# A change to a kernel

A Trainium2 kernel in raw Bass. Each change is traced through the code before it is run; then its result is given, and at the end why.

## The inputs

From the reference program:

~~~python
D_MODEL = 1024
BATCH = 1
SEQ = 256
DEPTH = 1
HEAD_DIM = 64
N_HEADS_FOX = 8
N_HEADS_DIL = 8
D_FOX = N_HEADS_FOX * HEAD_DIM
D_DIL = N_HEADS_DIL * HEAD_DIM
D_MIX = D_FOX + D_DIL
D_PROJ = 3 * D_FOX + 3 * D_DIL + N_HEADS_FOX
DIL_PATTERNS = ((128, 1), (512, 4), (2048, 16))
BLOCK = 128
ROPE_THETA = 10000.0
N_GROUPS = 4
EXPERTS_PER_GROUP = 8
N_EXPERTS = N_GROUPS * EXPERTS_PER_GROUP
TOP_K_INNER = 2
D_EXPERT = 512
EPS = 1e-6
NEG = -1e30
FORGET_BIAS_INIT = 3.0
DEPTH_2 = 2
GRID_W = 64
CTX_LEN = 256
N_DIFF_HEADS = 6
DIFF_HEAD_DIM = 64
DIFF_V_DIM = 2 * DIFF_HEAD_DIM
N_FOURIER_GROUPS = 4
FOURIER_GROUP_DIM = 64
ATTN_QK_W = N_DIFF_HEADS * 2 * DIFF_HEAD_DIM
ATTN_V_W = N_DIFF_HEADS * DIFF_V_DIM
FOURIER_W = N_FOURIER_GROUPS * FOURIER_GROUP_DIM
EVEN_IN_W = 2 * ATTN_QK_W + ATTN_V_W + FOURIER_W
EVEN_MIX_W = ATTN_V_W + FOURIER_W
CONV_K = 3
N_EXPERTS_2 = 16
EC_CAPACITY_FACTOR = 2
D_EXPERT_2 = 1024
ROPE_BASE = 10000.0
Q_BLOCK = 128
N_ODD = DEPTH_2 // 2
def setup_inputs(seed=0):
    out = dict(first_inputs(seed))
    for name, value in second_inputs(seed + 1).items():
        if name != "x":
            out[name + "_2"] = value
    return out
def setup_inputs(seed=0):
    import zlib
    import numpy as np
    out = dict(_drawn_inputs(seed))
    spreads = {}
    factors = {'q_norm_fox': 4.823,
     'k_norm_fox': 3.163,
     'q_norm_dil': 2.936,
     'k_norm_dil': 3.381,
     'out_norm_fox': 2.724,
     'out_norm_dil': 3.616,
     'b_router_group': 8.0,
     'b_router_expert': 4.656,
     'norm_mix_2': 5.848,
     'norm_ffn_2': 6.842,
     'attn_q_norm_2': 8.0,
     'attn_k_norm_2': 8.0,
     'lam_q1_2': 3.204,
     'lam_k1_2': 3.01,
     'lam_q2_2': 4.155,
     'lam_k2_2': 3.607,
     'attn_subln_2': 8.0}
    for name, (base, spread) in spreads.items():
        noise = np.random.default_rng([zlib.crc32(name.encode()), seed]).standard_normal(out[name].shape)
        drawn = base * np.exp(spread * noise) if base else spread * noise
        out[name] = __import__('jax').numpy.asarray(drawn.astype(out[name].dtype))
    for name, factor in factors.items():
        out[name] = (out[name] * factor).astype(out[name].dtype)
    return out
~~~

## The kernel

This version passes the check below. Parts that the changes do not touch are left out, as marked.

~~~python
from contextlib import ExitStack
import numpy as np
import concourse.bass as bass
from concourse import mybir
F32 = mybir.dt.float32
I32 = mybir.dt.int32
ALU = mybir.AluOpType
ACT = mybir.ActivationFunctionType
AX = mybir.AxisListType
P = 128
S = 256
T = S // P
D = 1024
KD = D // P
NC = 512
HD = 64
EPS = 1e-6
NEG = -1e30
SLOTS = 6
C = 32
E1, E2 = 32, 16
EP = 16
# ... lines 23 to 28 left out
        self.nf, self.nd, self.per = nf, nd, 2 * nf + nd
        self.arrived, self.done = arrived, done
        self.first, self.done0, self.k0 = first, done0, k0
        self.scale, self.shift, self.gate = scale, shift, gate
# ... lines 33 to 49 left out
    nf = HD // 4
# ... lines 51 to 69 left out
    at, cols = {}, 0
    for name, a in parts.items():
        at[name] = (cols, a.shape[1])
        cols += a.shape[1]
    return at, np.concatenate([a.astype(np.float32) for a in parts.values()], 1)
CONST_AT, CONST = constants()
COLS = ["norm_mix", "norm_ffn", "out_norm", "norm_mix0", "norm_mix1", "norm_ffn0", "norm_ffn1", "subln", "c", "c_ctx",
        "b00", "b01", "b03", "b04", "b10", "b11", "b13", "b14", "conv0", "conv1", "conv2", "b_forget"]
ROWS = ["q_fox", "k_fox", "q_dil", "k_dil", "q_att", "k_att", "lam_q1", "lam_k1", "lam_q2", "lam_k2", "b_router"]
ROW_W = [HD] * 10 + [G1 + E1]
ROW_AT = dict(zip(ROWS, np.cumsum([0] + ROW_W[:-1]).tolist()))
SH_M, SC_M, G_M, SH_F, SC_F, G_F = range(6)
W_IN_COLS = {"qa": 0, "ka": 512, "va": 1024, "qb": 1536, "kb": 2048, "vb": 2560}
CHUNKS1 = ["qa", "ka", "qb", "kb", "va", "vb"]
def plan_items():
    items, at = [], {}
# ... lines 86 to 102 stand in the diff
    items += [("moe",)] * (6 * E2)
    at["proj3"] = len(items)
# ... lines 105 to 110 left out
def transformer_blocks(nc, x, ctx_in, w_in, w_out, w_gate, w_up, w_down, ada_w, ada_b, attn_w_in, attn_w_out,
                       conv_w_in, conv_w_out, moe_w_gate, moe_w_up, moe_w_down, router, const_in, cols_in, rows_in, out,
                       stop=None):
    items, ITEM = plan_items()
    stack = ExitStack()
    with stack:
        def sb(name, shape, dt=F32):
            return stack.enter_context(nc.sbuf_tensor(name, shape, dt))
        def sem(name):
            return stack.enter_context(nc.semaphore(name))
        bank = [stack.enter_context(nc.psum_tensor(f"bank{i}", [P, NC], F32)) for i in range(8)]
        ring = [sb(f"ring{i}", [P, KD, NC]) for i in range(SLOTS)]
        cb = sb("cb", [P, CONST.shape[1]])
        cols = sb("cols", [P, len(COLS), KD])
        rows = sb("rows", [P, sum(ROW_W)])
        router_sb = sb("router_sb", [P, KD, G1 + E1 + 2 * E2 + 8])
        h = sb("h", [P, T, D])
        xn = sb("xn", [P, T, D])
        hT = sb("hT", [P, KD, S])
        gate_rows = sb("gate_rows", [P, 2, 2, D])
        mod = sb("mod", [P, 2, 4, KD])
        mod_ctx = sb("mod_ctx", [P, 2, KD])
        condT = sb("condT", [P, KD, 32])
        zero_col = sb("zero_col", [P, 1])
        minus_half = sb("minus_half", [P, 8])
        small = sb("small", [P, 256])
        flag = sb("flag", [P, 1], I32)
        arena = sb("arena", [P, ARENA])
        arena_at = [0]
        def carve(*shape, at=None):
            n = int(np.prod(shape))
            if at is not None:
                arena_at[0] = at
            a = arena[:, arena_at[0]:arena_at[0] + n]
            arena_at[0] += n
            assert arena_at[0] <= ARENA, arena_at[0]
            if len(shape) == 2:
                return a.rearrange("p (a b) -> p a b", b=shape[1])
            if len(shape) == 3:
                return a.rearrange("p (a b c) -> p a b c", b=shape[1], c=shape[2])
            return a
# ... lines 152 to 154 left out
        def row(name, n=HD):
# ... lines 156 to 158 left out
        ident = const("ident")
# ... lines 160 to 169 left out
        x_loaded, const_loaded, ctx_loaded = sem("x_loaded"), sem("const_loaded"), sem("ctx_loaded")
        dve_chain, act_chain, pool_chain = sem("dve_chain"), sem("act_chain"), sem("pool_chain")
        chain_at = {"dve": 0, "act": 0, "pool": 0}
        def dve_step(ins):
            chain_at["dve"] += 1
            ins.then_inc(dve_chain, 1)
            nc.vector.wait_ge(dve_chain, chain_at["dve"])
        sums_ready, roots_done = sem("sums_ready"), sem("roots_done")
        chain_at["sums"] = chain_at["roots"] = 0
        def rooted(ins, sums, n):
            dve_step(ins)
            chain_at["sums"] += 1
            nc.vector.tensor_scalar(sums, sums, n * EPS, None, ALU.add).then_inc(sums_ready, 1)
            nc.vector.wait_ge(roots_done, chain_at["sums"])
        def root_pool(dst, src):
            chain_at["roots"] += 1
            nc.gpsimd.wait_ge(sums_ready, chain_at["roots"])
            nc.gpsimd.tensor_tensor(dst, src, minus_half[:, 0:src.shape[1]], ALU.pow).then_inc(roots_done, 1)
        def pool_step(ins):
# ... lines 189 to 223 stand in the diff
                pe.wait_ge(s, v)
            for kp in range(4):
                n = 2 * i + kp // 2
                if n:
                    pe.wait_ge(hT_dve if kp % 2 else hT_act, n)
                for kk in range(2):
                    for t in range(T):
                        last = nc.tensor.transpose(TR[kp % 2][:, kk * S + t * P:kk * S + (t + 1) * P],
                                                   xn[:, t, 2 * kp + kk::KD], ident)
                last.then_inc(tr_done, 1)
        def tr_act(i, dst, scale, shift):
            for kp in (0, 2):
                nc.scalar.wait_ge(tr_done, 4 * i + kp + 1)
                for kk in range(2):
                    k = 2 * kp + kk
                    bias = zero_col[:, 0:1] if shift is None else shift[:, k:k + 1]
                    last = nc.scalar.activation(dst[:, k, :], TR[0][:, kk * S:(kk + 1) * S], ACT.Identity, bias=bias,
                                                scale=scale[:, k:k + 1])
                last.then_inc(hT_act, 1)
        def tr_dve(i, dst, scale, shift):
            for kp in (1, 3):
                nc.vector.wait_ge(tr_done, 4 * i + kp + 1)
                for kk in range(2):
                    k = 2 * kp + kk
                    bias = zero_col[:, 0:1] if shift is None else shift[:, k:k + 1]
                    last = nc.vector.tensor_scalar(dst[:, k, :], TR[1][:, kk * S:(kk + 1) * S], scale[:, k:k + 1], bias,
                                                   ALU.mult, ALU.add)
                last.then_inc(hT_dve, 1)
        def hT_ready(i):
            return [(hT_act, 2 * (i + 1)), (hT_dve, 2 * (i + 1))]
# ... lines 254 to 264 stand in the diff
                i = ITEM["ada", s] + n
                wait_item(pe, i)
                for kk in range(KD):
                    j = kk % 4
                    last = nc.tensor.matmul(AB[n][32 * j:32 * j + 32, :], condT[:, kk, :], ring[i % SLOTS][:, kk, :],
                                            start=(kk < 4), stop=(kk >= 4))
                last.then_inc(item_done, 1)
        def ada_rows_act(s):
            if s:
                nc.scalar.wait_ge(ada_sums, s)
            for n in range(2):
                nc.scalar.wait_ge(item_done, done_at[ITEM["ada", s] + n])
                nc.scalar.activation(ada_R[:, n * NC:(n + 1) * NC], AB[n][:, :], ACT.Copy).then_inc(ada_rows, 1)
        def ada_sum_pe(s):
            pe = nc.tensor
            pe.wait_ge(ada_rows, 2 * (s + 1))
            if s % 6 in (G_M, G_F):
                for n in range(2):
                    last = nc.tensor.matmul(AB[n][:, :], const("row0"), ada_R[:, n * NC:(n + 1) * NC], start=True, stop=True)
            else:
                for k in range(KD):
                    last = nc.tensor.matmul(AB[0][:, 2 * k:2 * k + 2], ada_R[:, k::KD], const("rows"), start=True, stop=True)
            last.then_inc(ada_sums, 1)
# ... lines 288 to 308 left out
        def heads(name, units, sq, qn, tmp, first_ready):
# ... lines 310 to 421 left out
            def put_act(u):
# ... lines 423 to 427 left out
                for a, m, dst in un["put"]:
# ... lines 429 to 435 stand in the diff
            pe = nc.tensor
            for s, v in ready:
# ... lines 438 to 446 left out
        def out_dve(o, gate):
            dve = nc.vector
            for n in range(2):
                dve.wait_ge(item_done, done_at[ITEM["out", o] + n])
                sl = slice(n * NC, (n + 1) * NC)
                for t in range(T):
                    src = bank[2 * n + t][:, :]
                    if gate is not None:
                        dve_step(nc.vector.tensor_tensor(out_scaled[:, :], src, gate[:, sl], ALU.mult))
                        src = out_scaled[:, :]
# ... lines 457 to 462 stand in the diff
        bias1 = carve(8, S)
        bias0 = hT[:, 0:4, :].rearrange("p a b -> p (a b)").rearrange("p (h k) -> p h k", k=P)
# ... lines 465 to 467 left out
        sp, pr, pt = (a for a in (carve(2, S, at=temps_at), carve(2, S), carve(2, S)))
# ... lines 469 to 485 left out
        fg_mm, fg_z, fg_ln, fg_c = sem("fg_mm"), sem("fg_z"), sem("fg_ln"), sem("fg_c")
# ... lines 487 to 600 left out
        def out1_act(g):
# ... lines 602 to 605 left out
            nc.scalar.activation(sq_junk[:, :], xn[:, t, br * NC:(br + 1) * NC], ACT.Square,
                                 accum_out=small[:, 104 + g:105 + g]).then_inc(at_q, 1)
        def out1_norm_dve(g):
# ... lines 609 to 614 left out
            nc.vector.tensor_scalar(sl, sl, r, float(NC) ** 0.5, ALU.mult, ALU.mult).then_inc(at_n, 1)
        def out1_pool(g):
            root_pool(small[:, 108 + g:109 + g], small[:, 104 + g:105 + g])
        LAST1 = len(att1) - 1
# ... lines 619 to 648 stand in the diff
            pe = nc.tensor
            pe.wait_ge(const_loaded, 16 * 4)
            tr_pe(0, [(xn_done, 2)])
            forget_pe()
            for what, i in steps1():
# ... lines 654 to 661 stand in the diff
                elif what == "tr":
                    h1["tr_pe"](i)
# ... lines 664 to 671 left out
            tr_pe(1, [(at_n, 4)])
# ... lines 673 to 679 stand in the diff
                if what == "proj":
# ... lines 681 to 687 left out
                elif what == "out":
# ... lines 689 to 695 stand in the diff
                if what == "proj":
# ... lines 697 to 709 left out
                    out1_norm_dve(i)
# ... lines 711 to 717 stand in the diff
                out1_pool(g)
        arena_at[0] = 0
        xgT = carve(KD, EP * C)
        sel = carve(T, EP * C)
# ... lines 722 to 797 left out
            nc.tensor.matmul(R[:, 0:E1], const("before"), one_a[:, 0, :], start=True, stop=True)
            nc.tensor.matmul(R[:, E1:2 * E1], const("ones"), one_a[:, 0, :], start=True, stop=False)
            nc.tensor.matmul(R[:, E1:2 * E1], const("before"), one_a[:, 1, :], start=False, stop=True)
# ... lines 801 to 856 left out
        def wait_moe_done(eng, M, i, r, k):
# ... lines 858 to 879 stand in the diff
            e0 = EP * half
            for t in range(T):
                last = v.tensor_tensor(four(sel[:, t, :]), iota, rankm[:, t, e0:e0 + EP].unsqueeze(2).broadcast_to([P, EP, C]),
                                       ALU.is_equal)
            last.then_inc(M.sel, 1)
            v.wait_ge(M.sel, k + 1)
            for t in range(T):
# ... lines 887 to 896 stand in the diff
            pe.wait_ge(M.xs, nth(e + 1, 1, r, k))
            for hf in range(M.nf):
# ... lines 899 to 1046 left out
        def expert_pool(M, k, e, r):
            pool = nc.gpsimd
            b = e % 2
            at = (r * (2 * C)) + e * C
            if e >= 2:
                wait_moe_done(pool, M, place_up(M, e - 2, M.nf - 1, 1), r, k)
            nc.gpsimd.nop(nofuse=True)
            nc.gpsimd.tensor_copy(xs[:, b * KD:(b + 1) * KD, :], xgT[:, :, bass.ds(at, C)]).then_inc(M.xs, 1)
            if e >= 2:
                pool.wait_ge(M.w_turned, nth(e - 1, 1, r, k))
            nc.gpsimd.nop(nofuse=True)
            for t in range(T):
# ... lines 1059 to 1092 stand in the diff
                slot = (M.first + i) % SLOTS
                nc.sync.dma_start(ring[slot][:, :, :].rearrange("p a b -> p (a b)").rearrange("p (k n) -> p k n", n=rows_.shape[2]),
# ... lines 1095 to 1121 left out
        M1 = Mixture(kind1, 1, 1, *main, ITEM["moe", 0], done_at[ITEM["moe", 0]] - 1, 0, col("norm_ffn"), None, None)
        MX = Mixture(kind1, 1, 1, [sem(f"more_arrived{i}") for i in range(SLOTS)], sem("more_item_done"), 0, 0, 2, col("norm_ffn"), None, None)
        shifted = sem("slots_shifted")
        def more_passes(eng, one_pass, at_end=None):
            eng.wait_ge(flag_done, 1)
            passes = eng.value_load(flag[0:1, 0:1], min_val=0, max_val=PC)
            with eng.If(passes > 0):
                with eng.Fori(0, passes) as p:
                    for half in range(2):
                        one_pass(p, (p * 2) + (2 + half), half)
                if at_end:
                    eng.wait_ge(MX.y_added, (passes * (2 * 4 * EP)) + 2 * 4 * EP)
                    eng.nop(nofuse=True)
# ... lines 1135 to 1144 left out
        M2 = [Mixture(kind2, 2, 2, *main, ITEM["moe", 1 + l], done_at[ITEM["moe", 1 + l]] - 1, l, mod[:, l, 3, :], mod[:, l, 2, :],
                      gate_rows[:, l, 1, :]) for l in range(2)]
        NH2 = 6
# ... lines 1148 to 1150 left out
        arena_at[0] = 0
        qT2, kT2 = carve(NH2, S), carve(NH2, 2 * S)
# ... lines 1153 to 1155 left out
        ctxT = carve(KD, S)
        temps2_at = arena_at[0]
        sq2, qn2, tmp2 = carve(2, NC), carve(2, NC), carve(NC)
        ctx_rows = carve(T, D, at=v_at)
        fT = carve(2, S, at=ctx_at)
        fCS = carve(T, NC, at=temps2_at)
        pr2 = carve(4, NC, at=ctx_at)
        mixw, mixT = carve(2, NC), carve(2, NC)
# ... lines 1164 to 1167 left out
        units2 = []
        for n in range(5):
# ... lines 1170 to 1182 left out
            for t in range(T):
# ... lines 1184 to 1188 left out
                elif n == 2:
                    un.update(gains=[(8, k_row)], put=[(0, 4, block(kT2[:, 2:6, :], T + t))])
                else:
# ... lines 1192 to 1198 stand in the diff
            pe = nc.tensor
            i = ITEM["proj2"] + 4
# ... lines 1201 to 1235 left out
        a2_s, a2_m, a2_e, a2_r, a2_p, a2_w = (sem("a2_" + n) for n in ("scores", "max", "exp", "recip", "first", "mixed"))
        a2_t, a2_c, a2_v, a2_o, a2_q, a2_n = (sem("a2_" + n) for n in ("turned", "copied", "values", "out", "outsq", "normed"))
        att2 = [(t, hd) for t in range(T) for hd in range(NH2)]
        negm2, lsum2, neglam = small[:, 160:184], small[:, 184:208], small[:, 208:209]
        r2 = small[:, 212:216]
# ... lines 1241 to 1253 left out
        def lambda_act():
            nc.scalar.wait_ge(lam_dot, 1)
            nc.scalar.activation(small[:, 216:218], small[:, 216:218], ACT.Exp).then_inc(lam_exp, 1)
        def scores2_pe(u):
            pe = nc.tensor
            t, hd = att2[u]
            if u == 0:
                pe.wait_ge(fy_c, 1)
                for s_, v in h2["done"]:
# ... lines 1263 to 1284 stand in the diff
            r = r2[:, 2 * (u % 2):2 * (u % 2) + 2]
# ... lines 1286 to 1298 stand in the diff
            v.wait_ge(a2_r, u + 1)
            v.scalar_tensor_tensor(mixw[:, u % 2, :], pr2[:, 2 * (u % 2) + 1, :], r2[:, 2 * (u % 2) + 1:2 * (u % 2) + 2],
                                   mixw[:, u % 2, :], ALU.mult, ALU.add).then_inc(a2_w, 1)
# ... lines 1302 to 1317 stand in the diff
            pe.wait_ge(a2_c, u + 1)
# ... lines 1319 to 1337 left out
        L2 = len(att2) - 1
        def steps2():
            for u in range(NU2):
                yield "proj", u
                if u >= 2:
                    yield "tr", u - 2
# ... lines 1344 to 1363 stand in the diff
                elif what == "fourier":
# ... lines 1365 to 1367 left out
                elif what == "turn":
# ... lines 1369 to 1385 stand in the diff
                elif what == "fourier":
# ... lines 1387 to 1423 stand in the diff
        conv = carve(KD, S)
        mix3 = carve(KD, S)
        c_copied, z_done, cv_done, mix_done = sem("c_copied"), sem("z_done"), sem("conv_done"), sem("mix_done")
        def odd_banks(i):
            return [bank[2 * (i % 3)], bank[2 * (i % 3) + 1]]
        def odd_pe():
# ... lines 1430 to 1433 left out
            for i in range(6):
# ... lines 1435 to 1447 left out
                                                start=(k == 0), stop=(k == KD - 1))
# ... lines 1449 to 1455 stand in the diff
                nc.scalar.wait_ge(item_done, done_at[ITEM["proj3"] + i])
                if n:
                    nc.scalar.wait_ge(z_done, 4)
# ... lines 1459 to 1467 stand in the diff
            for n in range(2):
# ... lines 1469 to 1475 left out
                for j in range(3):
                    for b in range(4):
# ... lines 1478 to 1481 left out
                        else:
                            ins = v.scalar_tensor_tensor(conv[:, c, :], zp[:, c, j:j + S], w, conv[:, c, :], ALU.mult, ALU.add)
# ... lines 1484 to 1491 left out
        stored = sem("stored")
        block = stack.enter_context(nc.Block())
# ... lines 1494 to 1499 stand in the diff
                for i in range(a, b):
                    what = items[i]
                    if i >= SLOTS:
                        sp.wait_ge(*released[i - SLOTS])
                    src, c = (ada_w[what[1]], what[2]) if what[0] == "ada" else (big[what[0]], what[1])
# ... lines 1505 to 1522 left out
            sp.wait_ge(M2[1].y_added, 8 * EP)
            sp.dma_start(out[0].rearrange("(t p) d -> p t d", p=P), h[:, :, :]).then_inc(stored, 16)
            sp.wait_ge(stored, 16)
        @block.gpsimd
        def _(pool):
            nc.gpsimd.memset(zero_col[:, :], 0.0)
# ... lines 1529 to 1571 stand in the diff
        @block.vector
        def _(dve):
            dve.wait_ge(setup_done, 1)
            dve.wait_ge(const_loaded, 16 * 4)
# ... lines 1576 to 1594 stand in the diff
        @block.tensor
# ... lines 1596 to 1636 left out
    router = [a["w_router_group"][0], a["w_router_expert"][0].transpose(1, 0, 2).reshape(D, E1),
              a["router_w_2"][0], a["router_w_2"][1], a["w_in"][0][:, 6 * NC:]]
# ... lines 1639 to 1652 left out
~~~

## The check

Each version is built for the chip and then run in the instruction-level simulator with its race detector on. The run must end, and the outputs must be finite and agree with the reference within bounds. A version can fail by a data race, a semaphore race, a deadlock, NaN or inf, wrong values, a read of memory that it has not written, or a refusal by the build. The simulator fills memory that was never written with NaN and refuses most reads of bytes that still belong to an earlier tile.

## Change 1, to the kernel above

~~~diff
--- before.py
+++ after.py
@@ -86,17 +86,18 @@
     for c, name in enumerate(CHUNKS1):
         at["proj1", c] = len(items)
         items.append(("w_in", W_IN_COLS[name]))
+    for c in range(6):
         at["ada", c] = len(items)
         items += [("ada", 0, c * D + n * NC) for n in range(2)]
-    for c in range(6):
-        at["ada", 6 + c] = len(items)
-        items += [("ada", 1, c * D + n * NC) for n in range(2)]
     at["out", 0] = len(items)
     items += [("w_out", n * NC) for n in range(2)]
     at["moe", 0] = len(items)
     items += [("moe",)] * (3 * E1)
     at["proj2"] = len(items)
     items += [("attn_w_in", n * NC) for n in range(5)]
+    for c in range(6):
+        at["ada", 6 + c] = len(items)
+        items += [("ada", 1, c * D + n * NC) for n in range(2)]
     at["out", 1] = len(items)
     items += [("attn_w_out", n * NC) for n in range(2)]
     at["moe", 1] = len(items)
@@ -189,35 +190,36 @@
             chain_at["pool"] += 1
             ins.then_inc(pool_chain, 1)
             nc.gpsimd.wait_ge(pool_chain, chain_at["pool"])
-        sq_done, xn_done = sem("sq_done"), sem("xn_done")
+        sq_done, norm_sums, norm_roots = sem("sq_done"), sem("norm_sums"), sem("norm_roots")
+        xn_done = sem("xn_done")
         tr_done, hT_act, hT_dve = sem("tr_done"), sem("hT_act"), sem("hT_dve")
-        sq_junk = sb("sq_junk", [P, NC])
         ss = small[:, 0:2]
         rs = small[:, 2:4]
         TR = [bank[6], bank[7]]
-        def norm_act(j, src, ready):
+        def norm_act(j, src, i, ready):
             act = nc.scalar
             for s, v in ready:
                 act.wait_ge(s, v)
-            if j:
-                act.wait_ge(xn_done, 2 * j)
-            for t in range(T):
-                for n in range(2):
-                    if j or t or n:
-                        act.wait_ge(sq_done, 4 * j + 2 * t + n)
-                    nc.scalar.activation(sq_junk[:, :], src[:, t, n * NC:(n + 1) * NC], ACT.Square,
-                                         accum_out=small[:, 4 + 2 * t + n:5 + 2 * t + n]).then_inc(sq_done, 1)
-        def norm_dve(j, src, i):
+            if i:
+                act.wait_ge(tr_done, 4 * i)
+            nc.scalar.activation(xn[:, 0, :], src[:, 0, :], ACT.Square, accum_out=ss[:, 0:1]).then_inc(sq_done, 1)
+            act.wait_ge(norm_roots, j + 1)
+            nc.scalar.activation(xn[:, 0, :], src[:, 0, :], ACT.Copy, scale=rs[:, 0:1]).then_inc(xn_done, 1)
+        def norm_dve(j, src, i, ready):
             dve = nc.vector
-            dve.wait_ge(sq_done, 4 * (j + 1))
+            for s, v in ready:
+                dve.wait_ge(s, v)
             if i:
                 dve.wait_ge(tr_done, 4 * i)
-            rooted(nc.vector.tensor_reduce(ss, small[:, 4:8].rearrange("p (t n) -> p t n", n=2), AX.X, ALU.add), ss, D)
-            for t in range(T):
-                nc.vector.tensor_scalar(xn[:, t, :], src[:, t, :], rs[:, t:t + 1], float(D) ** 0.5,
-                                        ALU.mult, ALU.mult).then_inc(xn_done, 1)
-        def norm_pool():
-            root_pool(rs, ss)
+            dve_step(nc.vector.tensor_tensor_reduce(out=xn[:, 1, :], in0=src[:, 1, :], in1=src[:, 1, :], scale=1.0, scalar=0.0,
+                                                    op0=ALU.mult, op1=ALU.add, accum_out=ss[:, 1:2]))
+            dve.wait_ge(sq_done, j + 1)
+            nc.vector.tensor_scalar(ss, ss, 1.0 / D, EPS, ALU.mult, ALU.add).then_inc(norm_sums, 1)
+            dve.wait_ge(norm_roots, j + 1)
+            nc.vector.tensor_scalar(xn[:, 1, :], src[:, 1, :], rs[:, 1:2], None, ALU.mult).then_inc(xn_done, 1)
+        def norm_pool(j):
+            nc.gpsimd.wait_ge(norm_sums, j + 1)
+            nc.gpsimd.tensor_tensor(rs, ss, minus_half[:, 0:T], ALU.pow).then_inc(norm_roots, 1)
         def tr_pe(i, ready):
             pe = nc.tensor
             for s, v in ready:
@@ -254,11 +256,14 @@
         setup_done, cond_done, gate_loaded = sem("setup_done"), sem("cond_done"), sem("gate_loaded")
         ada_rows, ada_sums, ada_used = sem("ada_rows"), sem("ada_sums"), sem("ada_used")
         AB = [bank[4], bank[5]]
-        ada_R = carve(D, at=0)
+        ada_R = hT[:, 4:8, :].rearrange("p a b -> p (a b)")
         def ada_mm_pe(s):
             pe = nc.tensor
             if s == 0:
                 pe.wait_ge(cond_done, 2)
+                pe.wait_ge(fg_z, 1)
+            elif s == 6:
+                pe.wait_ge(fy_c, 1)
             else:
                 pe.wait_ge(ada_used, s)
             for n in range(2):
@@ -429,7 +434,7 @@
                     ins = nc.scalar.activation(dst, TR[q % 2][:, a * P:(a + m) * P].rearrange("p (m q) -> p m q", q=P), ACT.Copy)
                 ins.then_inc(put_, 1)
             return dict(proj_pe=proj_pe, post_act=post_act, post_dve=post_dve, rope_pool=rope_pool, tr_pe=tr_heads_pe,
-                        put_act=put_act, done=[(put_, len(qk)), (vput, len(vs))], projected=pj, bank_free=free)
+                        put_act=put_act, done=[(put_, len(qk)), (vput, len(vs))], put=put_)
         out_added = sem("out_added")
         out_scaled = arena[:, ARENA - NC:ARENA]
         def out_pe(o, lhs, ready):
@@ -457,6 +462,8 @@
                     ins = nc.vector.tensor_tensor(h[:, t, sl], h[:, t, sl], src, ALU.add)
                     ins.then_inc(out_added, 1)
                     dve.wait_ge(out_added, 4 * o + 2 * n + t + 1)
+        arena_at[0] = 0
+        sq_junk = carve(NC)
         qT = [carve(4, S) for _ in range(2)]
         kT = [carve(4, S) for _ in range(2)]
         vv = [carve(T, NC) for _ in range(2)]
@@ -619,30 +626,24 @@
         def steps1():
             for u in range(len(units1)):
                 yield "proj", u
-                if u % 2:
-                    yield "ada_mm", u // 2
-                else:
-                    if u:
-                        yield "ada_sum", u // 2 - 1
                 if u >= 2:
                     yield "tr", u - 2
-            yield "ada_sum", 5
             for u in (len(units1) - 2, len(units1) - 1):
                 yield "tr", u
             yield "bias", 0
-            s = 6
-            for u in range(LAST1 + 3):
+            s = 0
+            for u in range(LAST1 + 4):
                 if u <= LAST1:
                     yield "scores", u
-                if 1 <= u <= LAST1 + 1:
-                    yield "turn", u - 1
-                if u >= 2:
-                    yield "values", u - 2
-                    if (u - 2) % 8 == 7:
-                        yield "out", (u - 2) // 8
-                if u % 5 == 2 and s < 12:
+                if 2 <= u <= LAST1 + 2:
+                    yield "turn", u - 2
+                if u >= 3:
+                    yield "values", u - 3
+                    if (u - 3) % 8 == 7:
+                        yield "out", (u - 3) // 8
+                if u % 5 == 2 and s < 6:
                     yield "ada_mm", s
-                if u % 5 == 4 and s < 12:
+                if u % 5 == 4 and s < 6:
                     yield "ada_sum", s
                     s += 1
         def block1_pe():
@@ -654,8 +655,6 @@
                 if what == "proj":
                     h1["proj_pe"](i)
                 elif what == "ada_mm":
-                    if i == 0:
-                        pe.wait_ge(fg_z, 1)
                     ada_mm_pe(i)
                 elif what == "ada_sum":
                     ada_sum_pe(i)
@@ -673,7 +672,7 @@
             out_pe(0, hT, hT_ready(1))
         def block1_act():
             act = nc.scalar
-            norm_act(0, h, [(x_loaded, 16)])
+            norm_act(0, h, 0, [(x_loaded, 16)])
             tr_act(0, hT, col("norm_mix"), None)
             forget_act()
             for what, i in steps1():
@@ -689,7 +688,7 @@
                     out1_act(i)
             tr_act(1, hT, col("out_norm"), None)
         def block1_dve():
-            norm_dve(0, h, 0)
+            norm_dve(0, h, 0, [(x_loaded, 16)])
             tr_dve(0, hT, col("norm_mix"), None)
             forget_dve()
             for what, i in steps1():
@@ -711,7 +710,7 @@
             tr_dve(1, hT, col("out_norm"), None)
             out_dve(0, None)
         def block1_pool():
-            norm_pool()
+            norm_pool(0)
             for u in range(len(units1)):
                 h1["rope_pool"](u)
             for g in range(4):
@@ -858,22 +857,39 @@
             eng.wait_ge(M.done, nth(M.done0 + i + 1, M.per, r, k - M.k0))
         GATHER = [bank[1], bank[2]]
         YB = [bank[5], bank[6]]
-        def gather_pe(M, k):
-            pe = nc.tensor
-            pe.wait_ge(M.sel, k + 1)
+        PARTS = [(0, 2 * C), (2 * C, EP * C)]
+        def gather_pe(M, k, part):
+            pe = nc.tensor
+            a, b = PARTS[part]
+            if part == 0:
+                pe.wait_ge(M.sel, k + 1)
+            else:
+                pe.wait_ge(M.u_copied, (k * (EP * M.nf)) + 2 * M.nf)
+                pe.wait_ge(M.act, (k * (EP * M.nf)) + 2 * M.nf)
             for kk in range(KD):
                 if kk >= 2:
-                    pe.wait_ge(M.xg_dve if kk % 2 else M.xg_act, (k * 4) + kk // 2)
+                    pe.wait_ge(M.xg_dve if kk % 2 else M.xg_act, (k * KD) + (4 * part + kk // 2))
                 for t in range(T):
-                    last = nc.tensor.matmul(GATHER[kk % 2][:, :], xn[:, t, kk::KD], sel[:, t, :], start=(t == 0), stop=(t == T - 1))
+                    last = nc.tensor.matmul(GATHER[kk % 2][:, 0:b - a], xn[:, t, kk::KD], sel[:, t, a:b], start=(t == 0), stop=(t == T - 1))
                 last.then_inc(M.gathered, 1)
-        def gather_act(M, k):
+            pe.wait_ge(M.xg_act, (k * KD) + 4 * (part + 1))
+            pe.wait_ge(M.xg_dve, (k * KD) + 4 * (part + 1))
+            pe.nop(nofuse=True)
+        def gather_act(M, k, part):
+            a, b = PARTS[part]
             for kk in range(0, KD, 2):
-                nc.scalar.wait_ge(M.gathered, (k * KD) + (kk + 1))
+                nc.scalar.wait_ge(M.gathered, (k * 2 * KD) + (KD * part + kk + 1))
                 bias = zero_col[:, 0:1] if M.shift is None else M.shift[:, kk:kk + 1]
-                nc.scalar.activation(xgT[:, kk, :], GATHER[0][:, :], ACT.Identity, bias=bias,
+                nc.scalar.activation(xgT[:, kk, a:b], GATHER[0][:, 0:b - a], ACT.Identity, bias=bias,
                                      scale=M.scale[:, kk:kk + 1]).then_inc(M.xg_act, 1)
-        def gather_dve(M, k, half):
+        def gather_dve(M, k, part):
+            v = nc.vector
+            a, b = PARTS[part]
+            for kk in range(1, KD, 2):
+                v.wait_ge(M.gathered, (k * 2 * KD) + (KD * part + kk + 1))
+                bias = zero_col[:, 0:1] if M.shift is None else M.shift[:, kk:kk + 1]
+                v.tensor_scalar(xgT[:, kk, a:b], GATHER[1][:, 0:b - a], M.scale[:, kk:kk + 1], bias, ALU.mult, ALU.add).then_inc(M.xg_dve, 1)
+        def select_dve(M, k, half):
             v = nc.vector
             iota = const("iota").unsqueeze(1).broadcast_to([P, EP, C])
             four = lambda a: a.rearrange("p (e c) -> p e c", c=C)
@@ -887,10 +903,6 @@
                 last = v.tensor_tensor(four(wsel[:, t, :]), four(sel[:, t, :]),
                                        comb[:, t, e0:e0 + EP].unsqueeze(2).broadcast_to([P, EP, C]), ALU.mult)
             last.then_inc(M.wsel, 1)
-            for kk in range(1, KD, 2):
-                v.wait_ge(M.gathered, (k * KD) + (kk + 1))
-                bias = zero_col[:, 0:1] if M.shift is None else M.shift[:, kk:kk + 1]
-                v.tensor_scalar(xgT[:, kk, :], GATHER[1][:, :], M.scale[:, kk:kk + 1], bias, ALU.mult, ALU.add).then_inc(M.xg_dve, 1)
         def expert_up_pe(M, k, e, r):
             pe = nc.tensor
             b = e % 2
@@ -1059,34 +1071,40 @@
                 last = nc.gpsimd.tensor_copy(ws[:, b * T + t, :].rearrange("p (j c) -> p j c", c=C),
                                              wsel[:, t, bass.ds(at, C)].unsqueeze(1).broadcast_to([P, 4, C]))
             last.then_inc(M.ws, 1)
-        def all_experts(eng, step, M, k):
+        def all_experts(eng, step, M, k, between=None):
             step(M, k, 0, 0)
             step(M, k, 1, 0)
+            if between:
+                between()
             with eng.Fori(0, EP // 2 - 1) as r:
                 step(M, k, 2, r)
                 step(M, k, 3, r)
         def pass_pe(M, k):
-            gather_pe(M, k)
-            all_experts(nc.tensor, expert_pe, M, k)
+            gather_pe(M, k, 0)
+            all_experts(nc.tensor, expert_pe, M, k, lambda: gather_pe(M, k, 1))
             expert_down_pe(M, k, EP - 1, 0)
             expert_back_pe(M, k, EP - 1, 0)
         def pass_act(M, k):
-            gather_act(M, k)
-            all_experts(nc.scalar, expert_act, M, k)
+            gather_act(M, k, 0)
+            all_experts(nc.scalar, expert_act, M, k, lambda: gather_act(M, k, 1))
             if M.gate is None:
                 copy_z(M, k, EP - 1, 0, 0)
         def pass_dve(M, k, half):
-            gather_dve(M, k, half)
-            all_experts(nc.vector, expert_dve, M, k)
+            select_dve(M, k, half)
+            gather_dve(M, k, 0)
+            all_experts(nc.vector, expert_dve, M, k, lambda: gather_dve(M, k, 1))
             if M.gate is not None:
                 copy_z(M, k, EP - 1, 0, 0)
             copy_z(M, k, EP - 1, 1, 0)
             add_y_dve(M, k, EP - 1, 0)
         def pass_pool(M, k):
-            nc.gpsimd.wait_ge(M.xg_act, (k * 4) + 4)
-            nc.gpsimd.wait_ge(M.xg_dve, (k * 4) + 4)
+            def gathered(part):
+                nc.gpsimd.wait_ge(M.xg_act, (k * KD) + 4 * (part + 1))
+                nc.gpsimd.wait_ge(M.xg_dve, (k * KD) + 4 * (part + 1))
             nc.gpsimd.wait_ge(M.wsel, k + 1)
-            all_experts(nc.gpsimd, expert_pool, M, k)
+            gathered(0)
+            nc.gpsimd.nop(nofuse=True)
+            all_experts(nc.gpsimd, expert_pool, M, k, lambda: (gathered(1), nc.gpsimd.nop(nofuse=True)))
         def load_expert(M, k, e, r, src, free):
             def put(i, rows_):
                 free(M, k, i, r)
@@ -1192,7 +1210,9 @@
                     w = (NC, AW - NC)[n - 3]
                     un.update(kind="v", cols=(0, w), put=[((0, w), v2[:, T + t, (n - 3) * NC:(n - 3) * NC + w])])
                 units2.append(un)
-        h2 = heads("h2", units2, sq2, qn2, tmp2, hT_ready(2) + hT_ready(4))
+        FIRST_CTX = next(u for u, un in enumerate(units2) if un["rope"] is None and un["kind"] == "qk")
+        units2[FIRST_CTX]["ready"] = hT_ready(4)
+        h2 = heads("h2", units2, sq2, qn2, tmp2, hT_ready(3))
         NU2 = len(units2)
         ft_c, fa_mm, fa_c, fy_mm, fy_c = sem("ft_c"), sem("fa_mm"), sem("fa_c"), sem("fy_mm"), sem("fy_c")
         def fourier_pe():
@@ -1263,22 +1283,22 @@
                     pe.wait_ge(s_, v)
             for m in range(2):
                 w = 2 * u + m
-                if w >= 4:
-                    pe.wait_ge(a2_e, w - 3)
-                nc.tensor.matmul(bank[w % 4][:, :], qT2[m * HD:(m + 1) * HD, hd, t * P:(t + 1) * P],
+                if w >= 3:
+                    pe.wait_ge(a2_e, w - 2)
+                nc.tensor.matmul(bank[w % 3][:, :], qT2[m * HD:(m + 1) * HD, hd, t * P:(t + 1) * P],
                                  kT2[m * HD:(m + 1) * HD, hd, :], start=True, stop=True).then_inc(a2_s, 1)
         def max2_dve(u):
             for m in range(2):
                 w = 2 * u + m
                 nc.vector.wait_ge(a2_s, w + 1)
-                nc.vector.tensor_reduce(negm2[:, w:w + 1], bank[w % 4][:, :], AX.X, ALU.max, negate=True).then_inc(a2_m, 1)
+                nc.vector.tensor_reduce(negm2[:, w:w + 1], bank[w % 3][:, :], AX.X, ALU.max, negate=True).then_inc(a2_m, 1)
         def exp2_act(u):
             for m in range(2):
                 w = 2 * u + m
                 nc.scalar.wait_ge(a2_m, w + 1)
                 if u >= 2:
                     nc.scalar.wait_ge(a2_w, u - 1)
-                nc.scalar.activation(pr2[:, w % 4, :], bank[w % 4][:, :], ACT.Exp, bias=negm2[:, w:w + 1],
+                nc.scalar.activation(pr2[:, w % 4, :], bank[w % 3][:, :], ACT.Exp, bias=negm2[:, w:w + 1],
                                      accum_out=lsum2[:, w:w + 1]).then_inc(a2_e, 1)
         def recip2_dve(u):
             v = nc.vector
@@ -1286,13 +1306,13 @@
             v.wait_ge(a2_e, 2 * u + 2)
             dve_step(v.reciprocal(r, lsum2[:, 2 * u:2 * u + 2]))
             v.tensor_tensor(r[:, 1:2], r[:, 1:2], neglam, ALU.mult).then_inc(a2_r, 1)
-        def first2_pool(u):
-            pool = nc.gpsimd
-            pool.wait_ge(a2_r, u + 1)
+        def first2_act(u):
+            act = nc.scalar
+            act.wait_ge(a2_r, u + 1)
             if u >= 2:
-                pool.wait_ge(a2_t, u - 1)
-            nc.gpsimd.tensor_scalar(mixw[:, u % 2, :], pr2[:, 2 * (u % 2), :], r2[:, 2 * (u % 2):2 * (u % 2) + 1], None,
-                                    ALU.mult).then_inc(a2_p, 1)
+                act.wait_ge(a2_t, u - 1)
+            nc.scalar.activation(mixw[:, u % 2, :], pr2[:, 2 * (u % 2), :], ACT.Copy,
+                                 scale=r2[:, 2 * (u % 2):2 * (u % 2) + 1]).then_inc(a2_p, 1)
         def mix2_dve(u):
             v = nc.vector
             v.wait_ge(a2_p, u + 1)
@@ -1302,16 +1322,16 @@
         def turn2_pe(u):
             pe = nc.tensor
             pe.wait_ge(a2_w, u + 1)
-            if u >= 2:
-                pe.wait_ge(a2_c, u - 1)
+            if u:
+                pe.wait_ge(a2_c, u)
             for b in range(KB):
-                last = nc.tensor.transpose(bank[4 + u % 2][:, b * P:(b + 1) * P], mixw[:, u % 2, b * P:(b + 1) * P], ident)
+                last = nc.tensor.transpose(bank[3][:, b * P:(b + 1) * P], mixw[:, u % 2, b * P:(b + 1) * P], ident)
             last.then_inc(a2_t, 1)
         def copy2_act(u):
             nc.scalar.wait_ge(a2_t, u + 1)
             if u >= 2:
                 nc.scalar.wait_ge(a2_v, u - 1)
-            nc.scalar.activation(mixT[:, u % 2, :], bank[4 + u % 2][:, :], ACT.Copy).then_inc(a2_c, 1)
+            nc.scalar.activation(mixT[:, u % 2, :], bank[3][:, :], ACT.Copy).then_inc(a2_c, 1)
         def values2_pe(u):
             pe = nc.tensor
             t, hd = att2[u]
@@ -1344,20 +1364,29 @@
             yield "tr", NU2 - 2
             yield "tr", NU2 - 1
             yield "fourier", 0
-            for u in range(L2 + 3):
+            s = 6
+            for u in range(L2 + 4):
                 if u <= L2:
                     yield "scores", u
                 if 1 <= u <= L2 + 1:
-                    yield "turn", u - 1
-                if u >= 2:
-                    yield "values", u - 2
-                    if (u - 2) % NH2 == NH2 - 1:
-                        yield "out", (u - 2) // NH2
+                    yield "mix", u - 1
+                if 2 <= u <= L2 + 2:
+                    yield "turn", u - 2
+                if u >= 3:
+                    yield "values", u - 3
+                    if (u - 3) % NH2 == NH2 - 1:
+                        yield "out", (u - 3) // NH2
+                if u % 2 == 0 and s < 12:
+                    yield "ada_mm", s
+                if u % 2 == 1 and s < 12:
+                    yield "ada_sum", s
+                    s += 1
         def block2_pe():
             tr_pe(3, [(xn_done, 6)])
-            tr_pe(4, [(xn_done, 8)])
             for what, i in steps2():
                 if what == "proj":
+                    if i == FIRST_CTX:
+                        tr_pe(4, [(xn_done, 8), (h2["put"], FIRST_CTX - 2)])
                     h2["proj_pe"](i)
                 elif what == "tr":
                     h2["tr_pe"](i)
@@ -1369,17 +1398,21 @@
                     turn2_pe(i)
                 elif what == "values":
                     values2_pe(i)
+                elif what == "ada_mm":
+                    ada_mm_pe(i)
+                elif what == "ada_sum":
+                    ada_sum_pe(i)
             tr_pe(5, [(a2_o, 2)])
             out_pe(1, hT, hT_ready(5))
         def block2_act(ready):
-            act = nc.scalar
-            norm_act(2, ctx_rows, ready + [(ctx_loaded, 16)])
+            norm_act(2, h, 3, ready)
+            tr_act(3, hT, mod[:, 0, 1, :], mod[:, 0, 0, :])
+            norm_act(3, ctx_rows, 4, [(ctx_loaded, 16)])
             lambda_act()
-            tr_act(3, ctxT, mod_ctx[:, 1, :], mod_ctx[:, 0, :])
-            norm_act(3, h, ready)
-            tr_act(4, hT, mod[:, 0, 1, :], mod[:, 0, 0, :])
             for what, i in steps2():
                 if what == "proj":
+                    if i == FIRST_CTX:
+                        tr_act(4, ctxT, mod_ctx[:, 1, :], mod_ctx[:, 0, :])
                     h2["post_act"](i)
                 elif what == "tr":
                     h2["put_act"](i)
@@ -1387,37 +1420,42 @@
                     fourier_act()
                 elif what == "scores":
                     exp2_act(i)
+                elif what == "mix":
+                    first2_act(i)
                 elif what == "turn":
                     copy2_act(i)
+                elif what == "ada_mm":
+                    ada_rows_act(i)
             tr_act(5, hT, col("subln"), None)
-        def block2_dve():
+        def block2_dve(ready):
+            norm_dve(2, h, 3, ready)
+            tr_dve(3, hT, mod[:, 0, 1, :], mod[:, 0, 0, :])
+            norm_dve(3, ctx_rows, 4, [(ctx_loaded, 16)])
             lambda_dve()
-            norm_dve(2, ctx_rows, 3)
-            tr_dve(3, ctxT, mod_ctx[:, 1, :], mod_ctx[:, 0, :])
-            norm_dve(3, h, 4)
-            tr_dve(4, hT, mod[:, 0, 1, :], mod[:, 0, 0, :])
             for what, i in steps2():
                 if what == "proj":
+                    if i == FIRST_CTX:
+                        tr_dve(4, ctxT, mod_ctx[:, 1, :], mod_ctx[:, 0, :])
                     h2["post_dve"](i)
                 elif what == "scores":
                     max2_dve(i)
                     recip2_dve(i)
-                elif what == "turn":
+                elif what == "mix":
                     mix2_dve(i)
                 elif what == "out":
                     out2_dve(i)
+                elif what == "ada_sum":
+                    ada_use_dve(i)
             tr_dve(5, hT, col("subln"), None)
             out_dve(1, gate_rows[:, 0, 0, :])
         def block2_pool():
-            norm_pool()
-            norm_pool()
-            for u in range(NU2):
-                h2["rope_pool"](u)
-            for u in range(len(att2)):
-                first2_pool(u)
-                if u % NH2 == 1 and u > NH2:
+            norm_pool(2)
+            norm_pool(3)
+            for what, i in steps2():
+                if what == "proj":
+                    h2["rope_pool"](i)
+                elif what == "out":
                     root_pool(small[:, 224:230], small[:, 218:224])
-            root_pool(small[:, 224:230], small[:, 218:224])
         arena_at[0] = 0
         cg = carve(4, S)
         zp = carve(KD, S + 2)
@@ -1449,7 +1487,7 @@
                 last.then_inc(item_done, 1)
             out_pe(2, mix3, [(mix_done, 8)])
         def odd_act(ready):
-            norm_act(5, h, ready)
+            norm_act(5, h, 7, ready)
             tr_act(7, hT, mod[:, 1, 1, :], mod[:, 1, 0, :])
             for n in range(2):
                 i = 3 * n
@@ -1459,9 +1497,9 @@
                 for b in range(2):
                     last = nc.scalar.activation(cg[:, 2 * b:2 * b + 2, :], odd_banks(i)[b][:, :].rearrange("p (a s) -> p a s", a=2), ACT.Copy)
                 last.then_inc(c_copied, 1)
-        def odd_dve():
+        def odd_dve(ready):
             v = nc.vector
-            norm_dve(5, h, 7)
+            norm_dve(5, h, 7, ready)
             tr_dve(7, hT, mod[:, 1, 1, :], mod[:, 1, 0, :])
             dve_step(v.memset(zp[:, :, 0:1], 0.0))
             dve_step(v.memset(zp[:, :, S + 1:S + 2], 0.0))
@@ -1494,6 +1532,10 @@
         @block.sync
         def _(sp):
             sp.dma_start(h[:, :, :], x[0].rearrange("(t p) d -> p t d", p=P)).then_inc(x_loaded, 16)
+            sp.dma_start(cols[:, :, :], cols_in.rearrange("p (n k) -> p n k", k=KD)).then_inc(const_loaded, 16)
+            sp.dma_start(cb[:, :], const_in).then_inc(const_loaded, 16)
+            sp.dma_start(router_sb[:, :, :], router.rearrange("(p k) n -> p k n", k=KD)).then_inc(const_loaded, 16)
+            sp.dma_start(rows[:, :], rows_in.broadcast_to([P, sum(ROW_W)])).then_inc(const_loaded, 16)
             big = {"w_in": w_in[0], "w_out": w_out[0], "attn_w_in": attn_w_in[0], "attn_w_out": attn_w_out[0],
                    "conv_w_in": conv_w_in[0], "conv_w_out": conv_w_out[0]}
             def load(a, b):
@@ -1529,43 +1571,39 @@
             nc.gpsimd.memset(minus_half[:, :], -0.5)
             nc.gpsimd.memset(condT[:, :, :], 0.0).then_inc(setup_done, 1)
             block1_pool()
-            norm_pool()
+            norm_pool(1)
             for k in range(2):
                 pass_pool(M1, k)
             more_passes(pool, lambda p, k, half: pass_pool(MX, k))
             block2_pool()
-            norm_pool()
+            norm_pool(4)
             pass_pool(M2[0], 0)
-            norm_pool()
-            norm_pool()
+            norm_pool(5)
+            norm_pool(6)
             pass_pool(M2[1], 1)
         @block.scalar
         def _(act):
-            act.dma_start(cols[:, :, :], cols_in.rearrange("p (n k) -> p n k", k=KD)).then_inc(const_loaded, 16)
-            act.dma_start(cb[:, :], const_in).then_inc(const_loaded, 16)
-            act.dma_start(router_sb[:, :, :], router.rearrange("(p k) n -> p k n", k=KD)).then_inc(const_loaded, 16)
-            act.dma_start(rows[:, :], rows_in.broadcast_to([P, sum(ROW_W)])).then_inc(const_loaded, 16)
-            for l in range(2):
-                for n, sec in enumerate((G_M, G_F)):
-                    act.dma_start(gate_rows[:, l, n, :], ada_b[l:l + 1, sec * D:(sec + 1) * D].broadcast_to([P, D])).then_inc(gate_loaded, 16)
             act.wait_ge(setup_done, 1)
             act.wait_ge(const_loaded, 16 * 4)
             for c, name in enumerate(("c", "c_ctx")):
                 nc.scalar.activation(condT[:, :, c], col(name), ACT.Silu).then_inc(cond_done, 1)
+            for l in range(2):
+                for n, sec in enumerate((G_M, G_F)):
+                    act.dma_start(gate_rows[:, l, n, :], ada_b[l:l + 1, sec * D:(sec + 1) * D].broadcast_to([P, D])).then_inc(gate_loaded, 16)
             block1_act()
-            norm_act(1, h, [(out_added, 4)])
+            norm_act(1, h, 2, [(out_added, 4)])
             tr_act(2, hT, col("norm_ffn"), None)
             route1_act()
             for k in range(2):
                 pass_act(M1, k)
             more_passes(act, lambda p, k, half: pass_act(MX, k), at_end=True)
             block2_act([(M1.y_added, 8 * EP)])
-            norm_act(4, h, [(out_added, 8)])
+            norm_act(4, h, 6, [(out_added, 8)])
             tr_act(6, hT, mod[:, 0, 3, :], mod[:, 0, 2, :])
             route2_act(0)
             pass_act(M2[0], 0)
             odd_act([(M2[0].y_added, 4 * EP)])
-            norm_act(6, h, [(out_added, 12)])
+            norm_act(6, h, 8, [(out_added, 12)])
             tr_act(8, hT, mod[:, 1, 3, :], mod[:, 1, 2, :])
             route2_act(1)
             pass_act(M2[1], 1)
@@ -1576,19 +1614,19 @@
             for name in ("k_fox", "k_dil", "k_att"):
                 dve_step(nc.vector.tensor_scalar(row(name), row(name), float(HD) ** 0.5, None, ALU.mult))
             block1_dve()
-            norm_dve(1, h, 2)
+            norm_dve(1, h, 2, [(out_added, 4)])
             tr_dve(2, hT, col("norm_ffn"), None)
             route1_dve()
             for k in range(2):
                 pass_dve(M1, k, k)
-            more_passes(dve, more_dve)
-            block2_dve()
-            norm_dve(4, h, 6)
+            more_passes(dve, more_dve, at_end=True)
+            block2_dve([(M1.y_added, 8 * EP)])
+            norm_dve(4, h, 6, [(out_added, 8)])
             tr_dve(6, hT, mod[:, 0, 3, :], mod[:, 0, 2, :])
             route2_dve(0)
             pass_dve(M2[0], 0, 0)
-            odd_dve()
-            norm_dve(6, h, 8)
+            odd_dve([(M2[0].y_added, 4 * EP)])
+            norm_dve(6, h, 8, [(out_added, 12)])
             tr_dve(8, hT, mod[:, 1, 3, :], mod[:, 1, 2, :])
             route2_dve(1)
             pass_dve(M2[1], 1, 0)
~~~

### Trace

1. Hunks in order.
- Items: ring order becomes six proj1, twelve ada for layer 0, two out, 96 moe, five proj2, twelve ada for layer 1, two out.
- Norm: token tile 0 goes to ScalarE and tile 1 to VectorE, with `norm_sums` and `norm_roots`; `sq_junk` leaves `sb`.
- Ada: `ada_R` moves to `hT[:, 4:8, :]`; new waits at s of 0 and 6.
- Heads: returns `put`, drops `projected` and `bank_free`.
- `sq_junk` is carved at arena 0.
- Attention 1: turn and values run one step later; ada s 0..5.
- Mixture: the gather is split into columns 0:64 and 64:512.
- Block 2: `h` is normed before the context, context transposes move to `FIRST_CTX`, scores use banks 0..2, turn uses bank 3, `first2` moves to ScalarE, ada s 6..11.
- Constant DMAs go to the sync queue; norm calls gain indices and ready waits.

2. Ring arithmetic. The first moe index was 6+24+2 = 32 and is now 6+12+2 = 20; both are 2 mod 6. `proj2` is 116, also 2 mod 6. The layer-0 moe of the second program starts at 116+5+12+2 = 135, as before (128+5+2). PE consumes in the same order: proj, fourier on `ITEM["proj2"] + 4`, ada 6..11, out 1. The slot phase around `MX`, whose first is 0, is therefore unchanged.

3. Norm values. `ss` becomes sum/D + EPS, the root is its power -0.5, and `scale=rs[:, 0:1]` applies it with no further factor. That equals the old `sqrt(D)` with `n * EPS`.

4. Can the norm buffers race? ScalarE writes `ss[:, 0:1]` with `sq_done` j+1; VectorE waits for it and for its own `dve_step` before scaling `ss`. GpSimd waits `norm_sums` j+1, and both engines wait `norm_roots` j+1. The junk squares in `xn` are overwritten only after that round trip. The next norm overwrites `rs` only after both engines pass `tr_done` 4*i, and those transposes needed `xn_done`. Calls are 0,1,2,3,4,5,6 on all three engines, with i of 0,2,3,4,6,7,8. Norm 3, i=4: `tr_done` 16 means tr 0..3, so `xn` from norm 2 has been read.

5. `xn` is also the gather's stationary operand. VectorE used to be held by `sq_done`; does it now start early? `block2_dve([(M1.y_added, 8 * EP)])`, `odd_dve([(M2[0].y_added, 4 * EP)])` and `at_end=True` for the extra passes give it the same waits as ScalarE. Attention output in `xn` is covered by i=2 (tr 1) and i=6 (tr 5).

6. `ada_R` in `hT`. In block 1 ada starts in the attention loop, after every proj matmul on PE. `ada_rows_act` waits `item_done` of a later matmul, and the Trainium skill's TensorE page says matmuls complete in program order, so the hT reads are over. `bias0` is `hT[:, 0:4, :]`, disjoint from 4:8. If attention has 32 units (four groups of eight), mm falls at u = 2,7,...,27 and sums at 4,...,29, all six before u = 34. Tr 1's writes to hT wait `tr_done`, behind `ada_sum` on PE.

7. Ada 6 waits `fy_c` instead of `ada_used` 6. Was AB read by VectorE for s=5? That read precedes VectorE's `out_dve(0)`, its later norms and its mixture work, whose increments PE waited on many times. Within block 2, mm falls at u = 0,2,...,10 and sums at 1,...,11, within 0..14. mm(7) at u=2 needs `ada_used` 7 from VectorE step 1, which needs `ada_sums` 7 from PE step 1, which needs `ada_rows` 14 from ScalarE step 0. No cycle.

8. Scores with three banks: w=3 waits `a2_e` 1, so exp 0 has freed bank 0; w=23 waits 21, so exp 20 has freed bank 2. Turn u waits `a2_c` u for single bank 3. Ada has 4 and 5; the values banks are left out.

9. A middle step, u=6. PE scores 6 needs `a2_e` 11 at w=13 (exp w 0..10, within unit 5). ScalarE exp 6 waits `a2_w` 5, mix(4), done in VectorE step 5. `first2_act(5)` waits `a2_r` 6 (VectorE step 5) and `a2_t` 4 (turn 3, PE step 5). Copy(4) waits turn(4), PE step 6, needing mix(4) and copy(3) from ScalarE step 5. Values(3) needs copy(3). Every wait points to an earlier step or to one already issued. Last: u=13 turns 11, u=14 does values(11) and out 1. GpSimd's `root_pool` follows the same two outs.

10. `mixw` overlays `fCS`, and ScalarE is its new writer. First write waits `a2_r` 1, downstream of scores, which waited `fy_c`. Closed. `ACT.Copy` with a [P,1] scale is within what the ScalarE page gives for ACTIVATE.

11. Context transposes at `FIRST_CTX`. Before it PE has issued head transposes for units 0..FIRST_CTX-3, exactly FIRST_CTX-2 of them; the wait on `h2["put"]` for that number means the TR banks were read out. ScalarE issued those puts in earlier steps, so the wait is met. Tr 4 needs `hT_act` and `hT_dve` 8 from tr 3. After it, the projection must wait for `ctxT` through `units2[FIRST_CTX]["ready"] = hT_ready(4)`. The reader of that key is inside the omitted `heads` lines; it cannot be checked. `ctx_rows` shares the v region, but v units come after tr 4, whose `xn_done` 8 closes the reads.

12. Split gather. `gathered` grows 16 per pass: part 1 of k=0 waits 9..16, matching `KD * part + kk + 1`. `xg_act` grows 8 per pass, 4 per part. Part 1 at kk=2 waits 5 and at the end 8. Columns: 448 fp32 fits one bank. Experts 0 and 1 read xgT 0:64; the loop starts at `2 * C` = 64. GpSimd waits part 1 before it.

13. Do banks 1 and 2 still hold expert 1's products when part 1 begins? PE waits `u_copied` and `act` at 2*nf beyond the pass base, then after part 1 waits both `xg` counts before expert 2 can write. The increments are in omitted lines, but EP*nf per pass fits one per block. Part 1 comes after both experts on every engine, so no queue waits on itself.

14. `sq_junk` at arena 0 is disjoint from `qT` while `out1_act` uses it. An omitted use in block 2 would hit `qT2`, but `block2_act` has no out step; nothing printed uses it there. Dropped `projected` and `bank_free` have no printed reader. Moved DMAs still total 64 on `const_loaded`; `gate_loaded` is still issued four times.

15. Weighing: no printed line yields a failure. The riskiest new access is PE's read of `ctxT` at `FIRST_CTX`, closed by the `ready` entry if `heads` honours it; next is bank reuse in gather part 1, closed by the `u_copied` and `act` waits. The forecast is a pass, with doubt resting on the omitted lines.

Verdict before the run: it passes the check (chance of passing: 70 in 100).

### Result

The version passed the check.

## Why change 1 passed

A near version failed with a data race:

~~~text
RaceCondition: Single-core race (core 0)
READ(h) without proper synchronization with prior op WRITE(h) which is DVE instruction #483, but this READ is only synchronized with DVE instructions through #481.
Prior Instruction I-3533 : DVE TensorTensor wait:S[m1_y]>=128 out=[dt.float32@h_set+1536:[[2048, 128], [1, 512]]] in=[dt.float32@h_set+1536:[[2048, 128], [1, 512]], dt.float32@bank6_set:[[512, 128], [1, 512]]] op=AluOpType.add  update:S[m1_y_added]++1
[cut]
~~~

From that version to this one (the hunks that bear on the fault; 7 others are left out):

~~~diff
--- before.py
+++ after.py
@@ -1495,7 +1498,7 @@
                     last = nc.scalar.activation(cg[:, 2 * b:2 * b + 2, :], odd_banks(i)[b][:, :].rearrange("p (a s) -> p a s", a=2), ACT.Copy)
                 last.then_inc(c_copied, 1)
-        def odd_dve():
+        def odd_dve(ready):
             v = nc.vector
-            norm_dve(5, h, 7, [])
+            norm_dve(5, h, 7, ready)
             tr_dve(7, hT, mod[:, 1, 1, :], mod[:, 1, 0, :])
             dve_step(v.memset(zp[:, :, 0:1], 0.0))
@@ -1612,17 +1615,17 @@
                 dve_step(nc.vector.tensor_scalar(row(name), row(name), float(HD) ** 0.5, None, ALU.mult))
             block1_dve()
-            norm_dve(1, h, 2, [])
+            norm_dve(1, h, 2, [(out_added, 4)])
             tr_dve(2, hT, col("norm_ffn"), None)
             route1_dve()
             for k in range(2):
                 pass_dve(M1, k, k)
-            more_passes(dve, more_dve)
-            block2_dve([])
-            norm_dve(4, h, 6, [])
+            more_passes(dve, more_dve, at_end=True)
+            block2_dve([(M1.y_added, 8 * EP)])
+            norm_dve(4, h, 6, [(out_added, 8)])
             tr_dve(6, hT, mod[:, 0, 3, :], mod[:, 0, 2, :])
             route2_dve(0)
             pass_dve(M2[0], 0, 0)
-            odd_dve()
-            norm_dve(6, h, 8, [])
+            odd_dve([(M2[0].y_added, 4 * EP)])
+            norm_dve(6, h, 8, [(out_added, 12)])
             tr_dve(8, hT, mod[:, 1, 3, :], mod[:, 1, 2, :])
             route2_dve(1)
~~~

The easiest break is VectorE's new direct read of `h`. Before the change, `norm_dve` first waited `sq_done`, and ScalarE raised that only after its own ready waits, so VectorE's earlier adds to `h` were ordered through ScalarE. Now VectorE squares `src[:, 1, :]` itself, with nothing from ScalarE before it.

The near version passed empty lists: `norm_dve(5, h, 7, [])` and `block2_dve([])` among them. Its message names a DVE add into `h_set+1536`, that is token tile 1, columns 512 to 1023, waiting `S[m1_y]>=128` and incrementing `m1_y_added`. The reader is cut. It is likely the `tensor_tensor_reduce` of norm 2, because ScalarE's squares take tile 0 only.

The passing version hands VectorE `[(M1.y_added, 8 * EP)]`, which is 128, two passes of 4 * 16. It adds `at_end=True` for the extra passes, `M2[0].y_added` at 4 * EP, and `out_added` at 4, 8 and 12.

The deciding rule comes from the message and the Trainium skill's VectorE page alike: being later on VectorE's queue does not make a read after a write safe; a semaphore wait does. The stale read on a chip was not run.

The trace in hindsight. Step 5 decided it: it asked whether VectorE starts early once `sq_done` no longer holds it, and quoted the waits that close this. It framed the risk through `xn`, while the near run broke on `h`. Steps 6 (32 units), 10 (the value of `ctx_at`), 11 (the reader of `ready`), 13 (`u_copied` and `act` increments) and 14 (other uses of `sq_junk`) rested on left-out lines. The pass settles those doubts for the simulator only. Step 15 ranked the `ctxT` read and the bank reuse above the `h` read that actually failed nearby.

To carry over. When work moves onto an engine that used to be held by another engine's semaphore, list what that semaphore ordered indirectly, including the engine's own earlier writes, and check that each new first read waits for them.
